# A change to a kernel

A Trainium2 kernel in Tile. Each change is traced through the code before it is run; then its result is given, and at the end why.

## The inputs

From the reference program:

~~~python
D_MODEL = 1024
BATCH = 1
SEQ = 256
DEPTH = 2
N_MIXERS = 2
N_HEADS = 16
HEAD_DIM = D_MODEL // N_HEADS
BLOCK_Q = 128
POOL_WINDOWS = (2, 4, 8, 16)
N_POOL_GROUPS = len(POOL_WINDOWS)
POOL_GROUP = D_MODEL // N_POOL_GROUPS
D_FF = 2816
PLE_DIM = 256
EPS = 1e-6
N_MIXERS_2 = 3
HEAD_DIM_2 = 64
N_HEADS_2 = D_MODEL // HEAD_DIM_2
D_FF_2 = 4 * D_MODEL
ROPE_THETA = 10000.0
NORM_EPS = 1e-6
NEG_INF = -1e30
NSA_KV_GROUPS = 4
NSA_CMP_LEN = 32
NSA_CMP_STRIDE = 16
NSA_CMP_HIDDEN = 4 * HEAD_DIM_2
NSA_SEL_LEN = 64
NSA_TOP_N = 16
NSA_WINDOW = 512
NSA_SEL_QBLOCK = 32
NSA_FORCE_BONUS = 1000.0
FOX_QBLOCK = 128
SWA_KV_HEADS = 2
SWA_WINDOW = 128
BAND_QBLOCK = 128
N_LAYERS_A = len(range(0, DEPTH, N_MIXERS_2))
N_LAYERS_B = len(range(1, DEPTH, N_MIXERS_2))
N_LAYERS_C = len(range(2, DEPTH, N_MIXERS_2))
_drawn_inputs = setup_inputs
def setup_inputs(seed=0):
    out = dict(first_inputs(seed))
    for name, value in second_inputs(seed + 1).items():
        if name != "x":
            out[name + "_2"] = value
    return out
def setup_inputs(seed=0):
    import zlib
    import numpy as np
    out = dict(_drawn_inputs(seed))
    spreads = {}
    factors = {'q_norm': 4.208, 'k_norm': 4.619, 'norm_ple': 5.321}
    for name, (base, spread) in spreads.items():
        noise = np.random.default_rng([zlib.crc32(name.encode()), seed]).standard_normal(out[name].shape)
        drawn = base * np.exp(spread * noise) if base else spread * noise
        out[name] = jnp.asarray(drawn.astype(out[name].dtype))
    for name, factor in factors.items():
        out[name] = (out[name] * factor).astype(out[name].dtype)
    return out
~~~

## The kernel

This version passes the check below. Parts that the changes do not touch are left out, as marked.

~~~python
import math
from contextlib import ExitStack, contextmanager
import numpy as np
import concourse.bass as bass
import concourse.tile as tile
from concourse import mybir
from concourse._compat import with_exitstack
F32 = mybir.dt.float32
F32R = mybir.dt.float32r
BF16 = mybir.dt.bfloat16
I32 = mybir.dt.int32
AF = mybir.ActivationFunctionType
ALU = mybir.AluOpType
AX = mybir.AxisListType
PSUM = bass.MemoryType.PSUM
P = 128
T = 256
D = 1024
# ... lines 19 to 24 left out
DH = 64
H = 16
# ... lines 27 to 29 left out
NCMP = 15
FILL = 36
FILL0 = 20
# ... lines 33 to 40 stand in the diff
    def __init__(self, ctx, tc, d):
        self.tc, self.nc, self.d = tc, tc.nc, d
        pool = lambda name, bufs, **k: ctx.enter_context(tc.tile_pool(name=name, bufs=bufs, **k))
        self.cp = pool("cp", 1)
# ... lines 45 to 49 left out
        self.np = pool("np", 2)
        self.sp = pool("sp", 4)
        self.ps = pool("ps", 1, space=PSUM)
# ... lines 53 to 57 left out
        self.acc, self.nsq = None, 0
        self.marks = [()]
        self.relief = None
# ... lines 61 to 67 stand in the diff
    def restream(self, stream, banks):
        self.streams[stream] = [0] + [f"b{i}" for i in banks]
# ... lines 70 to 74 left out
        return self.ps.tile([P, 512], F32, tag=self.turn(stream), name=stream)
    def slot(self, stream, shape, dt):
        return self.hp.tile(shape, dt, tag=self.turn(stream), name=stream)
    def tmp(self, shape, dt, name):
        return self.tp.tile(shape, dt, tag="t", name=name)
    def gain(self, g, k):
        return self.gains[:, g * KD + k : g * KD + k + 1]
    def const(self, c, n):
        return self.cst[:, c : c + n]
    def setup(self):
        nc, cp = self.nc, self.cp
        self.gains = cp.tile([P, NGAIN * KD], F32, name="gains")
        self.cst = cp.tile([P, NCONST], F32, name="cst")
# ... lines 88 to 94 stand in the diff
        self.load_table(LOGEXP)
# ... lines 96 to 102 stand in the diff
        xv = self.d["xT"].rearrange("p (k t) -> p k t", k=KD)
        raw = self.wr.tile([P, 2048], F32, tag="wr", name="raw0")
        for k in range(0, KD, 2):
            t = cp.tile([P, 2, T], F32, name=f"x{k}")
            nc.sync.dma_start(t, xv[:, k : k + 2])
            nc.sync.dma_start(raw[:, k * 256 : (k + 2) * 256], self.d["ffn1_gu"][0, 0, :, k * 256 : (k + 2) * 256])
            self.x += [t[:, 0], t[:, 1]]
        self.early = raw
    def setup_rest(self):
# ... lines 112 to 119 stand in the diff
        n = ap.shape[-1]
        raw = self.early
        if raw is None:
            raw = self.wr.tile([P, 2048], F32, tag="wr", name=f"{name}_r")
# ... lines 124 to 127 left out
        hi = self.wh.tile([P, 2048], F32R, tag="wh", name=f"{name}_h")
        lo = self.wl.tile([P, 2048], F32R, tag="wl", name=f"{name}_l")
        step = -(-n // parts)
        self.marks.append(self.marks[-1])
        with ExitStack() as st:
            for m in self.waits.pop(len(self.marks), ()) + (self.marks[-4] if len(self.marks) > 3 else ()):
# ... lines 134 to 141 left out
    def mark(self, *ins):
        self.marks[-1] = ins
    def act(self, out, src, func, **k):
        if self.table is None:
            return self.nc.scalar.activation(out, src, func, **k)
        with self.tc.issue_after(self.table.ins):
            self.last_act = self.nc.scalar.activation(out, src, func, **k)
# ... lines 149 to 154 stand in the diff
            with self.tc.issue_after(self.last_act.ins):
                self.table = nc.scalar.preload_act_table_set(name)
    def split(self, hi, lo, src):
        a = self.nc.scalar.activation(hi, src, AF.Copy)
        return a, self.nc.vector.tensor_tensor(lo, src, hi.bitcast(F32), ALU.subtract)
    def mm3(self, out, ah, al, bh, bl, start, stop):
        mm = self.nc.tensor.matmul
        mm(out, ah, bh, start=start, stop=False)
        mm(out, ah, bl, start=False, stop=False)
        mm(out, al, bh, start=False, stop=stop)
    def proj(self, out, w, ncol, m0, m=P):
        hi, lo = w
# ... lines 167 to 170 left out
        hi, lo = w
        ts = slice(t * P, (t + 1) * P)
        mm = self.nc.tensor.matmul
# ... lines 174 to 178 left out
    def rsqrt(self, y, v, t):
        nc = self.nc
        nc.vector.tensor_scalar(y.bitcast(I32), v.bitcast(I32), -0.5, float(0x5F3759DF), op0=ALU.mult, op1=ALU.add)
        self.newton(y, v, t, 3)
    def newton(self, y, v, t, n):
        nc = self.nc
        for _ in range(n):
            nc.vector.tensor_tensor(t, y, y, ALU.mult)
            nc.vector.scalar_tensor_tensor(t, t, -0.5, v, op0=ALU.mult, op1=ALU.mult)
            i = nc.vector.scalar_tensor_tensor(y, t, 1.5, y, op0=ALU.add, op1=ALU.mult)
        return i
    def warm(self, n):
        ps = self.bank("w")
        with ExitStack() as st:
            if self.last_mm is not None:
# ... lines 194 to 215 stand in the diff
            self.last_mm = nc.tensor.matmul(ps[:, :T], self.ones, a, start=i == 0, stop=i == len(self.acc) - 1)
# ... lines 217 to 235 stand in the diff
        for t in range(2):
# ... lines 237 to 250 stand in the diff
        self.mark(hi, lo())
        if g != G_FFN1:
            self.square_acc(self.x[k], self.nc.gpsimd)
# ... lines 254 to 263 left out
        hi, lo = t[:, 0], t[:, 1]
# ... lines 265 to 280 left out
    def ffn(self, gu, down, g_next, first=False):
        nc = self.nc
        self.assign(w=("b", range(8)), hid=("h", range(22)))
# ... lines 284 to 290 stand in the diff
            w = self.wload(gu[i], f"gu{i}", dmas=4 if first and i == 1 else 1)
            if i == 0 and first:
# ... lines 293 to 299 stand in the diff
            t = self.tmp([P, 2, T], F32, "gus")
            for j in range(2):
                ps = self.bank("w")
                self.proj(ps[:, :T], w, 256, j * P)
                nc.vector.tensor_tensor(t[:, j], ps[:, :T], r, ALU.mult)
# ... lines 305 to 314 left out
    def add_x(self, m, ps, s, g_next):
        x = self.x[m]
        self.nc.vector.scalar_tensor_tensor(x, ps[:, :T], s, x, op0=ALU.mult, op1=ALU.add)
        self.done(m, g_next)
    def down(self, w, hid, ks, fin):
        for c in range(D // 256):
            ps = [self.bank("w") for _ in range(2)]
            k0 = 0
            for n in ks:
                hi, lo = self.wload(w[c, :, k0 * 256 : (k0 + n) * 256], "dn")
                for j in range(2):
                    for k in range(n):
                        s = slice(k * 256 + j * P, k * 256 + j * P + P)
                        h = hid[k0 + k]
                        self.mm3(
                            ps[j][:, :T], hi[:, s], lo[:, s], h[:, 0], h[:, 1], k0 + k == 0, k0 + k == len(hid) - 1
                        )
                k0 += n
# ... lines 333 to 346 stand in the diff
            for s in range(2):
                w = self.wload(wqkv[s * 4 + c], f"qk{s}")
                ps = self.bank("w")
                raw = self.slot("raw", [P, 2, 256], F32)
                for t in range(2):
                    self.proj_tok(ps[:, t * 256 : (t + 1) * 256], w, t)
                for t in range(2):
# ... lines 354 to 360 stand in the diff
                self.rsqrt(f[:, 2], f[:, 1], f[:, 3])
                n = self.slot("qkn", [P, 2, 256], F32)
                nc.vector.tensor_tensor(
                    n.rearrange("p t (h e) -> p (t h) e", e=DH),
# ... lines 365 to 368 left out
                pt = self.bank("a")
                for hh in range(2):
                    for t in range(2):
# ... lines 372 to 383 stand in the diff
            for t in range(2):
                self.proj_tok(ps[:, t * 256 : (t + 1) * 256], w, t)
# ... lines 386 to 409 stand in the diff
        a = self.slot("za", [P, 384], F32)
        self.act(a, zz, AF.Abs)
        self.act(a, a, AF.Exp, scale=-1.0)
        l = self.slot("zl", [P, 384], F32)
# ... lines 414 to 422 stand in the diff
        mm(po[r, 0:T], v[:, 0, hs], w[:, 0:256], start=True, stop=False)
        mm(po[r, P:T], v[:, 1, hs], w[:, 256:384], start=False, stop=True)
    def pool_mix(self, win, wgrp, g_next):
        nc = self.nc
        self.assign(
# ... lines 428 to 436 stand in the diff
                ps = self.bank("w")
                self.proj(ps[:, :T], w, 256, j * P)
                u = self.slot("u", [P, 16 + T], F32)
                nc.gpsimd.memset(u[:, :16], 0.0)
                nc.vector.tensor_tensor(u[:, 16:], ps[:, :T], r, ALU.mult)
                eng = nc.gpsimd if j else nc.vector
# ... lines 443 to 466 left out
    def ple(self, pT, wgate, wproj, g_next):
        nc = self.nc
        self.assign(w=("b", range(8)), pp=("h", (0, 1)))
        pr = self.tmp([P, 2, T], F32, "praw")
        nc.sync.dma_start(pr, pT.rearrange("p (k t) -> p k t", k=2))
# ... lines 472 to 478 stand in the diff
            w = self.wload(wgate[c], "pg")
            for j in range(2):
# ... lines 481 to 495 left out
    def post(self, w, hid, ks, g, g_next):
        with self.tc.tile_pool(name="mp", bufs=8) as mp:
            self.post_norm(mp, w, hid, ks, g, g_next)
    def post_norm(self, mp, w, hid, ks, g, g_next):
        nc = self.nc
        self.assign(w=("b", range(8)))
# ... lines 502 to 515 stand in the diff
                for i in range(len(tiles) + 1):
                    for k, done in ((tiles[i : i + 1], False), (tiles[max(i - 1, 0) : i], True)):
                        for k in k:
                            with ExitStack() as st:
                                if last is not None:
# ... lines 521 to 527 stand in the diff
            return
        self.warm(FILL)
# ... lines 530 to 532 left out
        hi, lo, last = {}, {}, None
        with ExitStack() as st:
            for i, k in steps:
                if last is not None:
# ... lines 537 to 543 stand in the diff
                    hi[k], lo[k] = self.norm_hi(k, g_next)
                else:
                    last = lo[k]()
                    st.close()
                    self.mark(hi[k], last)
                    self.square_acc(self.x[k], nc.gpsimd)
# ... lines 550 to 556 stand in the diff
            for j in range(2):
                ps = self.bank("w")
                self.proj(ps[:, :T], w, 256, j * P)
                t = self.tmp([P, 2, T], F32, "ups")
                nc.vector.scalar_tensor_tensor(t[:, 0], ps[:, :T], 0.0, r, op0=ALU.max, op1=ALU.mult)
                h = self.slot("hid2", [P, 2, T], F32R)
                nc.scalar.activation(t[:, 1], t[:, 0], AF.Square)
                self.mark(*self.split(h[:, 0], h[:, 1], t[:, 1]))
                hid.append(h)
        self.post(down, hid, (8, 8, 8, 8), g, g_next)
# ... lines 567 to 573 stand in the diff
        nc.gpsimd.tensor_tensor(t[:, 0], t[:, 0], self.rot[:, R_COS : R_COS + T], ALU.mult)
        nc.vector.tensor_tensor(dst, t[:, 0], t[:, 1], ALU.add)
    def compress(self, i, tok):
        nc = self.nc
        win = self.slot("win", [P, 2, 8, 4 * NCMP], F32)
        for gp in range(2):
            sw = self.bank("c")
# ... lines 581 to 583 left out
            for odd in range(2):
                for par in range(2):
                    src = tok[gp] if odd == par else sws
# ... lines 587 to 589 left out
                    for jh in range(2):
                        (nc.gpsimd if par else nc.vector).tensor_tensor(
                            win[pr, jh, :, g * NCMP : (g + 1) * NCMP],
                            sv[:, :, jh : jh + NCMP],
                            self.pos[pr, i, jh * 8 : (jh + 1) * 8, None].to_broadcast([DH, 8, NCMP]),
                            ALU.add,
                        )
# ... lines 597 to 616 stand in the diff
        y = hT[:, :, : 4 * NCMP]
        self.act(y, x, AF.Exp, scale=-1.0)
# ... lines 619 to 622 left out
    def nsa(self, g, g_next):
        with self.tc.tile_pool(name="nsa", bufs=1) as ap:
            o = self.nsa_heads(ap)
        self.post(self.d["nsa_out"], o, (8,), g, g_next)
    def nsa_heads(self, ap):
# ... lines 628 to 664 stand in the diff
            for j in range(2):
                i = 2 * c + j
                gp, rr = divmod(i, 4)
                ps = self.bank("w")
# ... lines 669 to 675 stand in the diff
        tok = []
        for gp in range(2):
            ps = self.bank("w")
            self.proj(ps[:, :T], w, 256, gp * P)
# ... lines 680 to 684 left out
            tok.append(t)
        toks.append(tok)
    def nsa_keys(self, i, c0, r, kT):
        w = self.wload(self.d["nsa_kv"][i], "ks")
# ... lines 689 to 695 stand in the diff
        v = self.slot("vs", [P, 2, 256], F32)
        for t in range(2):
            self.proj_tok(ps[:, t * 256 : (t + 1) * 256], w, t)
        for t in range(2):
            self.nc.scalar.activation(v[:, t], ps[:, t * 256 : (t + 1) * 256], AF.Copy, scale=rc[:, t : t + 1])
        vv.append(v)
# ... lines 702 to 704 left out
        ps = self.bank("w")
# ... lines 706 to 710 left out
        pt = self.bank("w")
# ... lines 712 to 715 left out
    def compress_keys(self, tok, w2, kT):
        nc = self.nc
        hT = self.compress(0, tok)
        pk = self.bank("c")
        for par in range(2):
            for k in range(2):
                rhs = hT[:, k, : 4 * NCMP].rearrange("p (a b c) -> p a b c", a=2, b=2)[:, :, par]
                nc.tensor.matmul(
                    pk[DH * par : DH * (par + 1), 0 : 2 * NCMP].rearrange("p (a c) -> p a c", a=2),
# ... lines 725 to 731 stand in the diff
        pv = self.bank("c")
        for gg in range(4):
            for k in range(2):
                nc.tensor.matmul(
# ... lines 736 to 763 stand in the diff
            cm = sc[:, 0:288].rearrange("p (t c) -> p t c", t=2)[:, :, 0:16]
            red = nc.vector.tensor_reduce
            red(nmx[:, c : c + 2], cm, axis=AX.X, op=ALU.max, negate=True)
            red(nmx[:, c + 2 : c + 3], sc[:, 16:144], axis=AX.X, op=ALU.max, negate=True)
# ... lines 768 to 787 left out
        for e in range(2):
            h = 4 * (2 * gp + e) + rr
            fv = f[:, 6 * e : 6 * e + 6].rearrange("p (b t) -> p b t", b=3)
            nc.vector.tensor_tensor(fv, fv, gate[:, :, h].rearrange("p t b -> p b t"), ALU.mult)
# ... lines 792 to 809 stand in the diff
                eng.tensor_scalar(p[:, 0:128], p[:, 0:128], f[:, c : c + 1], None, op0=ALU.mult)
                eng.tensor_scalar(p[:, 128:384], p[:, 128:384], f[:, c + 1 : c + 2], None, op0=ALU.mult)
                self.pv(po[rs], p, v, gs, False, last, nc.vector if last else nc.scalar)
        oh = self.slot("on", [P, 2, T], F32R)
        self.split(oh[:, 0], oh[:, 1], po[:, :T])
        return oh
    def pv(self, po, p, v, cols, first, last, eng):
        nc = self.nc
        pt = self.bank("a")
# ... lines 819 to 828 left out
    def fox(self, g, g_next):
        with self.tc.tile_pool(name="fox", bufs=1) as ap:
            o = self.fox_heads(ap)
        self.post(self.d["fox_out"], o, (8,), g, g_next)
# ... lines 833 to 845 stand in the diff
        ps = self.bank("w")
# ... lines 847 to 849 left out
        one = ap.tile([16, T], F32, name="fone")
        cb = ap.tile([P, T], BF16, name="cb")
# ... lines 852 to 855 left out
        self.act(b, b, AF.Ln, bias=1.0)
        nc.vector.scalar_tensor_tensor(b, a, 0.0, b, op0=ALU.min, op1=ALU.subtract)
        nc.gpsimd.memset(one, 1.0)
        nc.vector.tensor_tensor_scan(a, one, b, 0.0, op0=ALU.mult, op1=ALU.add)
        nc.gpsimd.memset(cb, 0.0)
        cp = ap.tile([16, T], BF16, name="cpart")
# ... lines 862 to 866 left out
        sel = ap.tile([P, H], BF16, name="sel")
        nc.vector.tensor_copy(sel, self.const(C_SEL, H))
        nsel = ap.tile([P, H], BF16, name="nsel")
        nc.vector.tensor_scalar(nsel, self.const(C_SEL, H), -1.0, None, op0=ALU.mult)
        o = []
        for c in range(4):
# ... lines 873 to 885 left out
            v = self.slot("fv", [P, 2, 256], F32)
            for t in range(2):
                self.proj_tok(ps[:, t * 256 : (t + 1) * 256], w, t)
            for t in range(2):
# ... lines 890 to 916 stand in the diff
        st = self.sp.tile([P, 6], F32, tag="fst", name="fst")
        p = self.slot("fp", [P, 384], F32)
        for t, sl in ((0, slice(0, 128)), (1, slice(128, 384))):
            nc.vector.tensor_reduce(st[:, t : t + 1], s[:, sl], axis=AX.X, op=ALU.max, negate=True)
            self.act(p[:, sl], s[:, sl], AF.Exp, bias=st[:, t : t + 1], accum_out=st[:, 2 + t : 3 + t])
        nc.vector.reciprocal(st[:, 4:6], st[:, 2:4])
        for t, sl in ((0, slice(0, 128)), (1, slice(128, 384))):
            eng = nc.vector if end else nc.gpsimd
            eng.tensor_scalar(p[:, sl], p[:, sl], st[:, 4 + t : 5 + t], None, op0=ALU.mult)
        hc = h % 4
        self.pv(po[rs], p, v, slice(hc * DH, (hc + 1) * DH), True, True, nc.vector if e else nc.scalar)
# ... lines 928 to 957 left out
def _consts():
# ... lines 959 to 963 left out
    end = np.arange(16)[None, :] * 16 + 31
    for t, o in ((0, C_MC), (1, C_CM1)):
        c[:, o : o + 16] = np.where((end <= i + t * P) & (end < 16 * NCMP + 31), 0, NEG)
    c[:, C_MC + 16 : C_MC + 144] = np.where(j > i, NEG, 0)
    c[:, C_MS : C_MS + P] = np.where(i >= j, NEG, 0)
    for g, w in enumerate(WINS):
        c[:, C_CNT + 16 * g : C_CNT + 16 * (g + 1)] = f(1) / np.minimum(np.arange(16) + 1, w).astype(f)
# ... lines 971 to 976 stand in the diff
    i, j = np.arange(P)[:, None], np.arange(P)[None, :]
    c = np.zeros((P, NROPE), f)
    for m in range(P):
        if m % DH < DH // 2:
# ... lines 981 to 1044 left out
~~~

## The check

Each version is built for the chip and then run in the instruction-level simulator with its race detector on. The run must end, and the outputs must be finite and agree with the reference within bounds. A version can fail by a data race, a semaphore race, a deadlock, NaN or inf, wrong values, a read of memory that it has not written, or a refusal by the build. The simulator fills memory that was never written with NaN and refuses most reads of bytes that still belong to an earlier tile. Tile gives a tile its slot at its first write; tiles of one tag take their slots in the order in which the code first writes them, while other ready work may be reordered; a deadlock over slots is found when the kernel is built.

## Change 1, to the kernel above

~~~diff
--- before.py
+++ after.py
@@ -33,8 +33,8 @@
 LOGEXP = "natural_log_exp_and_others"
 G_FFN1, G_MIX, G_FFN2, G_PLE, G_2, G_POOL = 0, 2, 4, 6, 8, 16
 NGAIN = 17
-C_ID, C_NT, C_MC, C_MS, C_CM1, C_CNT, C_SEL, C_VM = 0, 128, 256, 400, 528, 544, 608, 624
-NCONST = 625
+C_ID, C_NT, C_MC, C_MS, C_CM1, C_CNT, C_SEL, C_VM, C_II = 0, 128, 256, 400, 528, 544, 608, 624, 625
+NCONST = 685
 R_ROT, R_SWAP, R_COS, R_SIN = 0, 128, 256, 512
 NROPE = 768
 class Net:
@@ -61,7 +61,7 @@
         self.waits = {}
         self.last_mm = None
         self.last_hi = None
-        self.table = None
+        self.table, self.loaded = None, None
         self.last_act = None
     def assign(self, **streams):
         self.streams = {k: [0] + [f"{v[0]}{i}" for i in v[1]] for k, v in streams.items()}
@@ -88,7 +88,8 @@
         self.qkg = cp.tile([P, 2], F32, name="qkg")
         self.ident = self.const(C_ID, P)
         self.ones = cp.tile([P, P], F32, name="ones")
-        self.negones = cp.tile([P, P], F32, name="negones")
+        self.nt = cp.tile([P, P], F32R, name="nt")
+        self.negones = cp.tile([P, P], F32R, name="negones")
         self.eps = cp.tile([P, 1], F32, name="eps")
         self.identb = cp.tile([P, P], BF16, name="identb")
         self.maskb = cp.tile([P, 288], BF16, name="maskb")
@@ -96,7 +97,6 @@
         self.fill = cp.tile([P, T], BF16, name="fill")
         nc.gpsimd.memset(self.fill, 1.0)
         nc.gpsimd.memset(self.ones, 1.0)
-        nc.gpsimd.memset(self.negones, -1.0)
         nc.gpsimd.memset(self.eps, EPS)
         nc.scalar.dma_start(self.gains, self.d["gains"])
         self.x = []
@@ -112,8 +112,11 @@
         nc = self.nc
         nc.sync.dma_start(self.cst, self.d["consts"])
         nc.sync.dma_start(self.qkg, self.d["qk_gain"])
-        self.nc.vector.tensor_copy(self.identb, self.ident)
-        self.nc.vector.tensor_copy(self.maskb, self.const(C_MC, 288))
+        nc.vector.tensor_copy(self.identb, self.ident)
+        nc.vector.tensor_copy(self.maskb, self.const(C_MC, 288))
+        nc.vector.tensor_scalar(self.qkg[:, :1], self.qkg[:, :1], DH**-0.5, None, op0=ALU.mult)
+        nc.scalar.activation(self.nt, self.const(C_NT, P), AF.Copy)
+        nc.scalar.activation(self.negones, self.ones, AF.Copy, scale=-1.0)
     def wload(self, ap, name, parts=4, dmas=1):
         nc = self.nc
         eng = nc.gpsimd if self.relief == len(self.marks) else nc.vector
@@ -149,6 +152,9 @@
         return self.last_act
     def load_table(self, name):
         nc = self.nc
+        if name == self.loaded:
+            return
+        self.loaded = name
         if self.last_act is None:
             self.table = nc.scalar.preload_act_table_set(name)
         else:
@@ -194,22 +200,28 @@
                 st.enter_context(self.tc.issue_after(self.last_mm.ins))
             for _ in range(n):
                 self.nc.tensor.matmul(ps[:, :T], self.fill[:, :P], self.fill, start=True, stop=True)
-    def square_acc(self, src, eng, rows=1, tail=0):
+    def square_acc(self, src, eng, rows=1, tail=0, own=False):
         nc = self.nc
         i = self.nsq % KD
         if i == 0:
             self.acc = []
         self.nsq += 1
         apart = i < rows or i >= KD - tail
-        sq = self.np.tile([P, T], F32, tag="acc" if i < rows else "sq", name="sq", bufs=2 if i < rows else 3)
-        self.last_sq = nc.scalar.activation(sq, src, AF.Square)
+        if i >= rows and tail:
+            sq = self.tmp([P, T], F32, "sq")
+        else:
+            sq = self.np.tile([P, T], F32, tag="acc" if i < rows else "sq", name="sq", bufs=2 if i < rows else 3)
+        if own:
+            self.last_sq = eng.tensor_tensor(sq, src, src, ALU.mult)
+        else:
+            self.last_sq = nc.scalar.activation(sq, src, AF.Square)
         if apart:
             self.acc.append(sq)
         else:
             acc = self.acc[i % rows]
             eng.tensor_tensor(acc, acc, sq, ALU.add)
         return self.last_sq
-    def rstd_bc(self, fast=False, hold=None):
+    def rstd_bc(self, hold=None):
         nc = self.nc
         ps = self.bank("n" if "n" in self.streams else "w")
         for i, a in enumerate(self.acc):
@@ -217,19 +229,15 @@
         v = self.np.tile([P, T], F32, tag="nv", name="nv", bufs=1)
         t = self.np.tile([P, T], F32, tag="nt", name="nt", bufs=1)
         r = self.np.tile([P, T], F32, tag="nr", name="nr")
-        if fast:
-            self.act(t, ps[:, :T], AF.Ln, scale=1.0 / D, bias=self.eps)
-            e = self.act(r, t, AF.Exp, scale=-0.5)
+        self.act(t, ps[:, :T], AF.Ln, scale=1.0 / D, bias=self.eps)
+        e = self.act(r, t, AF.Exp, scale=-0.5)
         nc.vector.tensor_scalar(v, ps[:, :T], 1.0 / D, EPS, op0=ALU.mult, op1=ALU.add)
-        if fast:
-            i = self.newton(r, v, t, 1)
-            if hold is not None:
-                for k in range(3):
-                    self.waits[len(self.marks) + hold + k] = (e, i)
-        else:
-            self.rsqrt(r, v, t)
+        i = self.newton(r, v, t, 1)
+        if hold is not None:
+            for k in range(3):
+                self.waits[len(self.marks) + hold + k] = (e, i)
         return r
-    def rstd_col(self, fast=False):
+    def rstd_col(self):
         nc = self.nc
         ps = self.bank("n" if "n" in self.streams else "w")
         (a,) = self.acc
@@ -237,14 +245,10 @@
             nc.tensor.matmul(ps[:, t : t + 1], a[:, t * P : (t + 1) * P], self.ones[:, :1], start=True, stop=True)
         s = self.sp.tile([P, 6], F32, tag="rc", name="rc")
         v, t, r = s[:, 0:2], s[:, 2:4], s[:, 4:6]
-        if fast:
-            self.act(t, ps[:, 0:2], AF.Ln, scale=1.0 / D, bias=self.eps)
-            self.act(r, t, AF.Exp, scale=-0.5)
+        self.act(t, ps[:, 0:2], AF.Ln, scale=1.0 / D, bias=self.eps)
+        self.act(r, t, AF.Exp, scale=-0.5)
         nc.vector.tensor_scalar(v, ps[:, 0:2], 1.0 / D, EPS, op0=ALU.mult, op1=ALU.add)
-        if fast:
-            self.newton(r, v, t, 1)
-        else:
-            self.rsqrt(r, v, t)
+        self.newton(r, v, t, 1)
         return r
     def norm_in(self, k, g):
         hi, lo = self.norm_hi(k, g)
@@ -284,7 +288,7 @@
         if first:
             self.warm(FILL0)
         else:
-            r = self.rstd_bc(True)
+            r = self.rstd_bc()
             self.load_table("silu_and_others")
         hid = []
         for i in range(KF):
@@ -293,7 +297,7 @@
                 with self.tc.issue_after(self.last_hi.ins):
                     for k in range(KD):
                         self.square_acc(self.x[k], nc.vector if k % 2 else nc.gpsimd, 2)
-                r = self.rstd_bc(True)
+                r = self.rstd_bc()
                 self.load_table("silu_and_others")
             if i == 3 and first:
                 self.setup_rest()
@@ -333,14 +337,18 @@
             for j in range(2):
                 fin(c * 2 + j, ps[j])
     def stick(self, wqkv, wo, g_next):
+        with self.tc.tile_pool(name="stick", bufs=1) as ap:
+            o = self.stick_heads(ap, wqkv)
+        self.down(wo, o, (8,), lambda m, ps: self.add_x(m, ps, 1.0, g_next))
+    def stick_heads(self, ap, wqkv):
         nc = self.nc
         self.assign(
             w=("b", range(6)), z=("b", (3, 4, 5)), a=("b", (6,)), o=("b", (7,)), n=("b", (6, 7)),
-            raw=("h", (0, 1)), sqh=("h", (2, 3)), qkn=("h", (4, 5)), qkTs=("h", (6, 7, 8, 9)), v=("h", (10, 11)),
-            za=("h", (12, 13)), zl=("h", (14, 15)), zs=("h", (16, 17)), zw=("h", (18, 19)), os=("h", range(20, 28)),
+            raw=("h", (0, 1)), sqh=("h", (2, 3)), qkn=("h", (4, 5)), qkTs=("h", (6, 7, 8, 9, 32, 33)), v=("h", (10, 11)),
+            za=("h", (12, 13)), zl=("h", (14, 15)), zs=("h", (16, 17)), zw=("h", (18, 19)), zp=("h", (28, 29, 30, 31)), os=("h", range(20, 28)),
         )
         self.load_table(LOGEXP)
-        rc = self.rstd_col(True)
+        rc = self.rstd_col()
         o = []
         for c in range(4):
             qk = []
@@ -354,7 +362,7 @@
                     nc.scalar.activation(raw[:, t], ps[:, t * 256 : (t + 1) * 256], AF.Copy, scale=rc[:, t : t + 1])
                 sq = self.slot("sqh", [P, 8, DH], F32)
                 rawh = raw.rearrange("p t (h e) -> p (t h) e", e=DH)
-                nc.scalar.activation(sq, rawh, AF.Square)
+                nc.gpsimd.tensor_tensor(sq, rawh, rawh, ALU.mult)
                 f = self.sp.tile([P, 4, 8], F32, tag="f", name="f")
                 nc.vector.tensor_reduce(f[:, 0], sq, axis=AX.X, op=ALU.add)
                 nc.vector.tensor_scalar(f[:, 1], f[:, 0], 1.0 / DH, EPS, op0=ALU.mult, op1=ALU.add)
@@ -372,12 +380,19 @@
                         nc.tensor.transpose(
                             pt[:, hh * T + t * P : hh * T + (t + 1) * P], n[:, t, hh * P : (hh + 1) * P], self.ident
                         )
-                tt = self.slot("qkTs", [P, 2, T], F32)
-                nc.vector.tensor_scalar(
-                    tt.rearrange("p a t -> p (a t)"), pt, self.qkg[:, s : s + 1], None if s else DH**-0.5,
-                    op0=ALU.mult, **({} if s else {"op1": ALU.mult}),
-                )
-                qk.append(tt)
+                parts = [self.slot("qkTs", [P, 2, T], F32R) for _ in range(2)]
+                parts += [ap.tile([P, 2, T], F32R, tag="ql", name="ql", bufs=2)] if s == 0 else []
+                for e in range(2):
+                    rs, other = slice(DH * e, DH * (e + 1)), slice(DH * (1 - e), DH * (2 - e))
+                    src, g = pt[rs].rearrange("p (a t) -> p a t", a=2), self.qkg[rs, s : s + 1]
+                    nc.scalar.activation(parts[e][rs], src, AF.Copy, scale=g)
+                    if s == 0:
+                        nc.gpsimd.tensor_copy(parts[e][other], parts[e][rs])
+                    nc.vector.scalar_tensor_tensor(
+                        parts[e][other] if s else parts[2][rs], src, g, parts[e][rs].bitcast(F32),
+                        op0=ALU.mult, op1=ALU.subtract,
+                    )
+                qk.append(parts)
             w = self.wload(wqkv[8 + c], "v")
             ps = self.bank("w")
             v = self.slot("v", [P, 2, 256], F32)
@@ -386,24 +401,27 @@
             for t in range(2):
                 nc.scalar.activation(v[:, t], ps[:, t * 256 : (t + 1) * 256], AF.Copy, scale=rc[:, t : t + 1])
             self.restream("w", (0, 1, 2))
+            if c == 3:
+                self.restream("z", (4, 5, 6, 3))
             for hh in range(2):
                 po = self.bank("o")
                 for e in range(2):
-                    self.stick_head(po, qk[0][:, hh], qk[1][:, hh], v, 2 * hh + e, e)
+                    self.stick_head(po, qk[0][e][:, hh], qk[0][2][:, hh], qk[1][e][:, hh], v, 2 * hh + e, e)
                 oh = self.slot("os", [P, 2, T], F32R)
                 self.split(oh[:, 0], oh[:, 1], po[:, :T])
                 o.append(oh)
-        self.down(wo, o, (8,), lambda m, ps: self.add_x(m, ps, 1.0, g_next))
-    def stick_head(self, po, qT, kT, v, hc, e):
+        return o
+    def stick_head(self, po, qh, ql, ks, v, hc, e):
         nc = self.nc
         mm = nc.tensor.matmul
         r = slice(DH * e, DH * (e + 1))
         ms = self.maskb[:, 144:272]
-        nt = self.const(C_NT, P)
         z = self.bank("z")
         z0, z1 = z[:, 0:256], z[:, 256:384]
-        mm(z0, kT[r, 0:P], qT[r, :], start=True, stop=False)
-        mm(z1, kT[r, P:T], qT[r, P:T], start=False, stop=False)
+        mm(z0, ks[:, 0:P], qh, start=True, stop=False)
+        mm(z0, ks[r, 0:P], ql[r], start=False, stop=False)
+        mm(z1, ks[:, P:T], qh[:, P:T], start=False, stop=False)
+        mm(z1, ks[r, P:T], ql[r, P:T], start=False, stop=False)
         mm(z[:, 0:P], self.identb, ms, start=False, stop=False)
         mm(z1, self.identb, ms, start=False, stop=True)
         zz = z[:, 0:384]
@@ -414,9 +432,12 @@
         self.act(l, a, AF.Ln, bias=1.0)
         sp = self.slot("zs", [P, 384], F32)
         nc.vector.scalar_tensor_tensor(sp, zz, 0.0, l, op0=ALU.max, op1=ALU.add)
-        mm(z0, nt, sp[:, 0:256], start=False, stop=False, skip_group_check=True)
-        mm(z[:, P:T], self.negones, sp[:, 256:384], start=False, stop=False, skip_group_check=True)
-        mm(z1, nt, sp[:, 256:384], start=False, stop=True, skip_group_check=True)
+        parts = [self.slot("zp", [P, 384], F32R) for _ in range(2)]
+        self.split(parts[0], parts[1], sp)
+        for p in parts:
+            mm(zz, self.nt, p, start=False, stop=False, skip_group_check=True)
+        for p in parts:
+            mm(z[:, P:T], self.negones, p[:, 256:384], start=False, stop=p is parts[1], skip_group_check=True)
         w = self.slot("zw", [P, 384], F32)
         self.act(w, zz, AF.Exp)
         hs = slice(hc * DH, (hc + 1) * DH)
@@ -428,9 +449,11 @@
             w=("b", range(8)), u=("h", (0, 1, 2, 13)), pd=("h", (7, 8)), pool=("h", range(9, 13)),
             s0=("h", (3, 4)), s1=("h", (5, 6)),
         )
-        r = self.rstd_bc(True)
+        r = self.rstd_bc()
         wg = self.wload(wgrp, "grp")
         for g in reversed(range(4)):
+            if g == 0:
+                self.relief = len(self.marks)
             w = self.wload(win[g], "pin")
             pl = []
             for j in range(2):
@@ -472,7 +495,7 @@
         pp = [self.slot("pp", [P, 2, T], F32R) for _ in range(2)]
         for k in range(2):
             self.split(pp[k][:, 0], pp[k][:, 1], pr[:, k])
-        r = self.rstd_bc(True)
+        r = self.rstd_bc()
         self.load_table("sigmoid_and_others")
         wp = self.wload(wproj, "wp")
         for c in range(4):
@@ -502,14 +525,19 @@
         m = []
         def fin(i, ps):
             t = mp.tile([P, T], F32, tag="m", name="m")
-            a = self.square_acc(ps[:, :T], nc.vector, tail=2)
-            self.mark(nc.scalar.activation(t, ps[:, :T], AF.Copy, scale=self.gain(g, i)))
+            if i < 4:
+                self.mark(nc.scalar.activation(t, ps[:, :T], AF.Copy))
+                self.square_acc(t, nc.gpsimd, tail=2, own=True)
+            else:
+                a = self.square_acc(ps[:, :T], nc.vector, tail=2)
+                self.mark(nc.scalar.activation(t, ps[:, :T], AF.Copy))
             if i == KD - 1:
+                self.acc.insert(2 if len(ks) == 1 else 1, self.acc.pop(0))
                 self.marks[-2] = (a,)
                 self.relief = len(self.marks) + 1
             m.append(t)
         self.down(w, hid, ks, fin)
-        r = self.rstd_bc(True)
+        r = self.rstd_bc()
         if g_next is None:
             for eng, tiles in ((nc.vector, (0, 1, 2, 4, 5, 7)), (nc.gpsimd, (3, 6))):
                 last = None
@@ -521,7 +549,12 @@
                                     st.enter_context(self.tc.issue_after(last.ins))
                                 if done:
                                     last = eng.tensor_tensor(self.x[k], self.x[k], m[k], ALU.add)
+                                elif eng is nc.vector:
+                                    last = eng.scalar_tensor_tensor(
+                                        m[k], m[k], self.gain(g, k), r, op0=ALU.mult, op1=ALU.mult
+                                    )
                                 else:
+                                    eng.tensor_scalar(m[k], m[k], self.gain(g, k), None, op0=ALU.mult)
                                     last = eng.tensor_tensor(m[k], m[k], r, ALU.mult)
                             if done:
                                 self.done(k, None)
@@ -537,7 +570,9 @@
                     st.close()
                     st.enter_context(self.tc.issue_after(last.ins))
                 if i == 0:
-                    last = nc.vector.tensor_tensor(m[k], m[k], r, ALU.mult)
+                    last = nc.vector.scalar_tensor_tensor(
+                        m[k], m[k], self.gain(g, k), r, op0=ALU.mult, op1=ALU.mult
+                    )
                 elif i == 1:
                     last = nc.vector.tensor_tensor(self.x[k], self.x[k], m[k], ALU.add)
                     st.close()
@@ -550,7 +585,7 @@
     def mlp(self, up, down, g, g_next):
         nc = self.nc
         self.assign(w=("b", range(8)), hid2=("h", range(32)))
-        r = self.rstd_bc(True)
+        r = self.rstd_bc()
         hid = []
         for c in range(KF2 // 2):
             w = self.wload(up[c], "up")
@@ -567,7 +602,7 @@
     def rope(self, dst, ps, r, scale):
         nc = self.nc
         t = self.tmp([P, 2, T], F32, "rope")
-        nc.vector.scalar_tensor_tensor(t[:, 0], ps, scale, r, op0=ALU.mult, op1=ALU.mult)
+        self.mark(nc.vector.scalar_tensor_tensor(t[:, 0], ps, scale, r, op0=ALU.mult, op1=ALU.mult))
         sw = self.bank("rot")
         nc.tensor.matmul(sw[:, :T], self.rot[:, R_ROT : R_ROT + P], t[:, 0], start=True, stop=True)
         nc.vector.tensor_tensor(t[:, 1], sw[:, :T], self.rot[:, R_SIN : R_SIN + T], ALU.mult)
@@ -597,20 +632,23 @@
         ph = self.bank("c")
         for jh in range(2):
             w = self.wload(self.d["cmp_w1"][i, :, jh * 2048 : (jh + 1) * 2048], "cw1")
-            wi = [self.slot("winp", [P, 8, 4 * NCMP], F32R) for _ in range(2)]
-            self.split(wi[0], wi[1], win[:, jh])
             for j in range(8):
+                if j % 4 == 0:
+                    wi = self.slot("winp", [P, 4, 2, 4 * NCMP], F32R)
+                    self.split(wi[:, :, 0], wi[:, :, 1], win[:, jh, j : j + 4])
                 s = slice(j * 256, (j + 1) * 256)
-                o, st, en = ph[: 4 * NCMP, :256], jh == 0 and j == 0, jh == 1 and j == 7
-                nc.tensor.matmul(o, wi[0][:, j], w[0][:, s], start=st, stop=False)
-                nc.tensor.matmul(o, wi[0][:, j], w[1][:, s], start=False, stop=False)
-                nc.tensor.matmul(o, wi[1][:, j], w[0][:, s], start=False, stop=en)
-        h = self.tmp([P, 256], F32, "cmpa")[: 4 * NCMP]
-        nc.scalar.activation(h, ph[: 4 * NCMP, :256], AF.Copy)
+                st, en = jh == 0 and j == 0, jh == 1 and j == 7
+                both = wi[:, j % 4].rearrange("p i c -> p (i c)")
+                pair = [(8 * NCMP, both, w[0]), (4 * NCMP, wi[:, j % 4, 0], w[1])]
+                for q, (n, lhs, rhs) in enumerate(reversed(pair) if en else pair):
+                    nc.tensor.matmul(ph[:n, :256], lhs, rhs[:, s], start=st and q == 0, stop=en and q == 1)
+        h = self.tmp([P, 256], F32, "cmpa")[: 8 * NCMP]
+        nc.scalar.activation(h, ph[: 8 * NCMP, :256], AF.Copy)
         pt = self.bank("c")
         for k in range(2):
-            nc.tensor.transpose(
-                pt[:, k * 64 : k * 64 + 4 * NCMP], h[:, k * P : (k + 1) * P], self.ident[: 4 * NCMP, : 4 * NCMP]
+            nc.tensor.matmul(
+                pt[:, k * 64 : k * 64 + 4 * NCMP], h[:, k * P : (k + 1) * P], self.const(C_II, 4 * NCMP)[: 8 * NCMP],
+                start=True, stop=True,
             )
         hT = self.np.tile([P, 2, 64], F32, tag="hT", name="hT")
         x = pt[:, :128].rearrange("p (k c) -> p k c", k=2)[:, :, : 4 * NCMP]
@@ -628,37 +666,39 @@
         nc, d = self.nc, self.d
         self.assign(
             w=("b", (0, 1, 3, 4)), rot=("b", (2,)), z=("b", (3, 4, 5)), a=("b", (6,)), o=("b", (7,)), c=("b", (5, 6)), n=("b", (6, 7)),
-            win=("h", (0, 1)), winp=("h", (2, 3, 4, 5)), tok=("h", range(8, 12)), vs=("h", (6, 7)), on=("h", range(8, 16)), qT=("h", (16, 17)),
+            win=("h", (0, 1)), winp=("h", (2, 3, 4, 5)), tok=("h", range(8, 12)), keys=("h", range(12, 16)), vs=("h", (6, 7)), on=("h", range(8, 16)), qT=("h", (16, 17)), qs=("h", (4, 5)),
             pw=("h", (18, 19, 0)), pc=("h", (20, 21, 1)), cT=("h", (22,)), pTs=("h", (23, 2, 3)),
         )
         mm = nc.tensor.matmul
         self.load_table(LOGEXP)
-        r = self.rstd_bc(True, 4)
-        rc = self.rstd_col(True)
+        r = self.rstd_bc(4)
+        rc = self.rstd_col()
         self.rot = ap.tile([P, NROPE], F32, name="rot")
         nc.sync.dma_start(self.rot, d["rope"])
         self.pos = ap.tile([P, 2, 16], F32, name="pos")
         nc.sync.dma_start(self.pos, d["cmp_pos"].rearrange("p (i j) -> p i j", i=2))
         w2 = ap.tile([P, 2, 2, DH], F32, name="w2")
         nc.sync.dma_start(w2, d["cmp_w2"].rearrange("p (i k e) -> p i k e", i=2, k=2))
-        kT = [ap.tile([P, 528], F32, name=f"kT{gp}") for gp in range(2)]
-        vc = ap.tile([16, 4, DH], F32, name="vc")
-        for gp in range(2):
-            nc.gpsimd.memset(kT[gp][:, 271:272], 0.0)
+        kT = [self.cp.tile([P, 528], F32R, tag=f"xp{i}", name=f"kT{i}") for i in range(6)]
+        vc = ap.tile([P, 4, DH], F32, name="vc")
+        tcms = [ap.tile([P, 2, 2, 32], F32, name=f"tcm{i}") for i in range(2)]
+        for t in tcms:
+            nc.gpsimd.memset(t, 0.0)
         gate = ap.tile([P, 2, H, 3], F32, name="gateT")
         vv, toks = [], []
         self.nsa_tok(0, r, toks)
         self.nsa_tok(1, r, toks)
+        self.nsa_vals(4, rc, vv)
+        self.compress_keys(toks[0], w2, kT)
         self.nsa_keys(2, 272, r, kT)
-        self.compress_keys(toks[0], w2, kT)
         self.nsa_keys(3, 0, r, kT)
-        self.nsa_vals(4, rc, vv)
         self.compress_vals(toks[1], w2, vc)
         self.nsa_vals(5, rc, vv)
         self.nsa_gate(r, gate)
         self.restream("w", (0, 1))
         self.streams["rot"] = self.streams["w"]
-        self.restream("z", (2, 3, 4, 5))
+        self.restream("z", (2, 3, 4))
+        self.restream("a", (5, 6))
         o = []
         for c in range(4):
             w = self.wload(d["nsa_q"][c], "q")
@@ -669,7 +709,12 @@
                 self.proj(ps[:, :T], w, 256, j * P)
                 qT = self.slot("qT", [P, T], F32)
                 self.rope(qT, ps[:, :T], r, DH**-0.5)
-                o.append(self.nsa_pair(gp, rr, qT, kT[gp], vv, vc, gate, i == 7))
+                qs = self.slot("qs", [P, 2, T], F32R)
+                for e in range(2):
+                    rs, other = slice(DH * e, DH * (e + 1)), slice(DH * (1 - e), DH * (2 - e))
+                    nc.scalar.activation(qs[rs, e], qT[rs], AF.Copy)
+                    nc.vector.tensor_tensor(qs[other, e], qT[rs], qs[rs, e].bitcast(F32), ALU.subtract)
+                o.append(self.nsa_pair(gp, rr, qs, kT, vv, vc, tcms[i % 2], gate, i == 7))
         return o
     def nsa_tok(self, i, r, toks):
         w = self.wload(self.d["nsa_kv"][i], "kc")
@@ -689,7 +734,18 @@
         for gp in range(2):
             ps = self.bank("w")
             self.proj(ps[:, :T], w, 256, gp * P)
-            self.rope(kT[gp][:, c0 : c0 + T], ps[:, :T], r, 1.0)
+            t = self.slot("keys", [P, T], F32)
+            self.rope(t, ps[:, :T], r, 1.0)
+            self.put_keys(kT, gp, c0, T, t)
+    def put_keys(self, kT, gp, c0, n, src):
+        nc = self.nc
+        c = slice(c0, c0 + n)
+        for e in range(2):
+            rs, other = slice(DH * e, DH * (e + 1)), slice(DH * (1 - e), DH * (2 - e))
+            hi = kT[2 * gp + e]
+            nc.scalar.activation(hi[rs, c], src[rs], AF.Copy)
+            nc.vector.tensor_tensor(kT[4 + gp][rs, c], src[rs], hi[rs, c].bitcast(F32), ALU.subtract)
+            nc.gpsimd.tensor_copy(hi[other, c], hi[rs, c])
     def nsa_vals(self, i, rc, vv):
         w = self.wload(self.d["nsa_kv"][i], "vs")
         ps = self.bank("w")
@@ -725,7 +781,10 @@
                     w2[:, 0, k], rhs, start=k == 0, stop=k == 1,
                 )
         for gp in range(2):
-            nc.vector.tensor_copy(kT[gp][:, 256 : 256 + NCMP], pk[:, gp * NCMP : (gp + 1) * NCMP])
+            t = self.sp.tile([P, 16], F32, tag="kc", name="kc")
+            nc.gpsimd.memset(t[:, NCMP:], 0.0)
+            nc.vector.tensor_copy(t[:, :NCMP], pk[:, gp * NCMP : (gp + 1) * NCMP])
+            self.put_keys(kT, gp, 256, 16, t)
     def compress_vals(self, tok, w2, vc):
         nc = self.nc
         hT = self.compress(1, tok)
@@ -736,28 +795,32 @@
                     pv[:NCMP, gg * DH : (gg + 1) * DH], hT[:, k, gg * NCMP : (gg + 1) * NCMP], w2[:, 1, k],
                     start=k == 0, stop=k == 1,
                 )
-        nc.vector.tensor_copy(vc[:NCMP].rearrange("p g e -> p (g e)"), pv[:NCMP, : 4 * DH])
-    def nsa_pair(self, gp, rr, qT, kT, vv, vc, gate, end):
+        for i in range(4):
+            nc.scalar.activation(vc[32 * i : 32 * i + NCMP].rearrange("p g e -> p (g e)"), pv[:NCMP, : 4 * DH], AF.Copy)
+    def nsa_pair(self, gp, rr, qs, kT, vv, vc, pad, gate, end):
         nc = self.nc
         mm = nc.tensor.matmul
         mc = self.maskb[:, 16:144]
         po = self.bank("o")
         st = self.sp.tile([P, 4, 12], F32, tag="st", name="st")
         nmx, sm, f = st[:, 0], st[:, 1], st[:, 2]
-        tcm = self.np.tile([P, 2, 2, 16], F32, tag="tcm", name="tcm")
+        tcm = pad[:, :, :, :16]
         pw, pc = [], []
         for e in range(2):
-            q = qT[DH * e : DH * (e + 1)]
-            k = kT[DH * e : DH * (e + 1)]
+            rs = slice(DH * e, DH * (e + 1))
             sw = self.bank("z")
             sc = self.bank("z")
-            mm(sw[:, 0:128], q[:, 0:P], k[:, 0:128], start=True, stop=False)
+            def score(out, t, c0, c1):
+                ts = slice(t * P, (t + 1) * P)
+                mm(out, qs[:, e, ts], kT[2 * gp + e][:, c0:c1], start=True, stop=False)
+                mm(out, qs[rs, e, ts], kT[4 + gp][rs, c0:c1], start=False, stop=False)
+            score(sw[:, 0:128], 0, 0, 128)
             mm(sw[:, 0:128], self.identb, mc, start=False, stop=True)
-            mm(sw[:, 128:384], q[:, P:T], k[:, 0:256], start=True, stop=False)
+            score(sw[:, 128:384], 1, 0, 256)
             mm(sw[:, 256:384], self.identb, mc, start=False, stop=True)
-            mm(sc[:, 0:144], q[:, 0:P], k[:, 256:400], start=True, stop=False)
+            score(sc[:, 0:144], 0, 256, 400)
             mm(sc[:, 0:144], self.identb, self.maskb[:, 0:144], start=False, stop=True)
-            mm(sc[:, 144:416], q[:, P:T], k[:, 256:528], start=True, stop=False)
+            score(sc[:, 144:416], 1, 256, 528)
             mm(sc[:, 144:160], self.identb, self.maskb[:, 272:288], start=False, stop=False)
             mm(sc[:, 288:416], self.identb, mc, start=False, stop=True)
             c = 6 * e
@@ -792,18 +855,18 @@
         fc = f.rearrange("p (e c) -> p e c", e=2)[:, :, 0:2]
         nc.vector.tensor_tensor(tcm, tcm, fc[:, :, :, None].to_broadcast([P, 2, 2, 16]), ALU.mult)
         if end:
-            self.restream("a", (6, 2, 3))
+            self.restream("a", (5, 6, 2))
         ptc = self.bank("a")
-        for e in range(2):
-            for t in range(2):
-                nc.tensor.transpose(ptc[:16, (2 * e + t) * P : (2 * e + t + 1) * P], tcm[:, e, t], self.ident)
-        cT = self.slot("cT", [P, 512], F32)
-        nc.scalar.activation(cT[:16], ptc[:16], AF.Copy)
+        nc.tensor.transpose(ptc[:, :P], pad.rearrange("p e t c -> p (e t c)"), self.ident)
+        cT = self.slot("cT", [P, P], F32)
+        nc.scalar.activation(cT, ptc[:, :P], AF.Copy)
         for e in range(2):
             g = 2 * gp + e
             rs = slice(DH * e, DH * (e + 1))
             gs = slice(DH * g, DH * (g + 1))
-            mm(po[rs, 0:T], vc[:NCMP, g], cT[:NCMP, e * T : (e + 1) * T], start=True, stop=False)
+            for t in range(2):
+                cs = slice(32 * (2 * e + t), 32 * (2 * e + t) + NCMP)
+                mm(po[rs, t * P : (t + 1) * P], vc[cs, g], cT[cs], start=t == 0, stop=False)
             for p, n, v, last in ((pc[e], 2, vv[0], False), (pw[e], 4, vv[1], True)):
                 c = 6 * e + n
                 eng = nc.vector if end and e else nc.gpsimd
@@ -833,13 +896,13 @@
     def fox_heads(self, ap):
         nc, d = self.nc, self.d
         self.assign(
-            w=("b", range(6)), z=("b", (3, 4, 5)), a=("b", (6,)), o=("b", (7,)), n=("b", (6, 7)),
+            w=("b", range(6)), z=("b", (3, 4)), a=("b", (5, 6)), o=("b", (7,)), n=("b", (6, 7)),
             fqk=("h", range(6)), fv=("h", (6, 7, 8)), fp=("h", range(9, 13)), pTs=("h", range(13, 17)),
-            fon=("h", range(17, 25)),
+            fon=("h", range(17, 25)), fsk=("h", (25, 26, 27, 28)), fkl=("h", (29, 30, 31)),
         )
         self.load_table(LOGEXP)
-        r = self.rstd_bc(True)
-        rc = self.rstd_col(True)
+        r = self.rstd_bc()
+        rc = self.rstd_col()
         bf = ap.tile([16, 1], F32, name="bf")
         nc.sync.dma_start(bf, d["fox_b"])
         w = self.wload(d["fox_f"], "fl")
@@ -890,27 +953,34 @@
                 nc.scalar.activation(v[:, t], ps[:, t * 256 : (t + 1) * 256], AF.Copy, scale=rc[:, t : t + 1])
             self.restream("w", (0, 1, 2))
             for j in range(2):
+                qs = [self.slot("fsk", [P, 2, T], F32R) for _ in range(2)]
+                kl = self.slot("fkl", [P, T], F32R)
+                for e in range(2):
+                    rs, other = slice(DH * e, DH * (e + 1)), slice(DH * (1 - e), DH * (2 - e))
+                    for i, lo in ((0, qs[e][other, 0]), (1, kl[rs])):
+                        src, hi = qk[i][rs, j], qs[e][rs, i]
+                        nc.scalar.activation(hi, src, AF.Copy)
+                        nc.vector.tensor_tensor(lo, src, hi.bitcast(F32), ALU.subtract)
+                    nc.scalar.activation(qs[e][other, 1], qk[1][rs, j], AF.Copy)
                 po = self.bank("o")
                 for e in range(2):
                     h = 4 * c + 2 * j + e
-                    if h == H - 2:
-                        self.restream("a", (6, 2))
-                    self.fox_head(po, qk[0][:, j], qk[1][:, j], v, h, e, cb, sel, nsel, h == H - 1)
+                    self.fox_head(po, qs[e], kl, v, h, e, cb, sel, nsel, h == H - 1)
                 oh = self.slot("fon", [P, 2, T], F32R)
                 self.split(oh[:, 0], oh[:, 1], po[:, :T])
                 o.append(oh)
         return o
-    def fox_head(self, po, qT, kT, v, h, e, cb, sel, nsel, end):
+    def fox_head(self, po, qk, kl, v, h, e, cb, sel, nsel, end):
         nc = self.nc
         mm = nc.tensor.matmul
         rs = slice(DH * e, DH * (e + 1))
-        q, k = qT[rs], kT[rs]
         mc = self.maskb[:, 16:144]
         s = self.bank("z")
         for o, t, n in ((0, 0, 128), (128, 1, 256)):
             out = s[:, o : o + n]
             ts = slice(t * P, (t + 1) * P)
-            mm(out, q[:, ts], k[:, 0:n], start=True, stop=False)
+            mm(out, qk[:, 0, ts], qk[:, 1, 0:n], start=True, stop=False)
+            mm(out, qk[rs, 0, ts], kl[rs, 0:n], start=False, stop=False)
             mm(out, nsel[:80, h : h + 1].to_broadcast([80, P]), cb[:80, 0:n], start=False, stop=False)
             mm(out, cb[:80, ts], sel[:80, h : h + 1].to_broadcast([80, n]), start=False, stop=False)
             mm(out[:, n - P : n], self.identb, mc, start=False, stop=True)
@@ -971,6 +1041,7 @@
     for k in range(3):
         c[32 * k : 32 * k + 16, C_SEL : C_SEL + 16] = np.eye(16)
     c[:, C_VM] = np.arange(P) >= 31
+    c[: 8 * NCMP, C_II : C_II + 4 * NCMP] = np.tile(np.eye(4 * NCMP), (2, 1))
     return c
 def _rope():
     f = np.float32
~~~

### Trace

1. The hunks, in order.
- Constants and `setup`: `C_II` (60 columns), `loaded`, F32R tiles `nt` and `negones`; the `negones` memset is dropped.
- `setup_rest`: scales `qkg[:, :1]` by 1/8, writes `nt` and `negones`.
- `load_table`: skips a repeated name.
- `square_acc`: `own` path; `sq` from tag `t` when `tail` is set.
- `rstd_bc`, `rstd_col` and callers: `fast` removed.
- `stick`: pool `stick` (tag `ql`), slots h28-h33, hi/lo scores, F32R suffix sums, z on banks 4, 5, 6, 3 at c=3.
- `pool_mix`: `relief`.
- `post_norm`: gain moved to the scaling step, `acc` reordered.
- `rope`: a mark.
- `compress`: `wi` [P,4,2,60], `ph[:120]`, a matmul by `C_II`.
- `nsa_heads`: six `kT` in `cp` (tags `xp0`-`xp5`), `vc` [P,4,64], `tcms`, streams `keys`, `qs`; z = banks 2-4, a = banks 5, 6.
- `put_keys`, `compress_keys`, `compress_vals`: writers of `kT` and `vc`.
- `nsa_pair`: split scores, one transpose, two matmuls into `po` (bank 7).
- fox: `fsk`, `fkl`, split scores. `_consts`: `C_II`.

2. Setup. `setup_rest` is called at `i == 3 and first`, so `qkg` is scaled once, and the old `DH**-0.5` in `stick` is gone. `nt` and `negones` are written there and first read in `stick_head`. `C_II` ends at 625+60 = 685 = `NCONST`.

3. `post_norm`. For i=0, `sq` has tag `acc`; i=1..5 are added into it; i=6, 7 are appended. `acc` = [a0, s6, s7] becomes [s6, a0, s7] or [s6, s7, a0]. `start=i == 0` goes by position, so the sum is unchanged. `a` is bound in the `else` arm, which i=7 takes. For i<4 GpSimd squares `t`, an SBUF tile, never `ps`. Each of the three scaling paths applies `gain(g, k)` once.

4. `stick` scores. For s=0, e=0: ScalarE writes q-hi to `parts[0][0:64]`, GpSimd copies it to [64:128], VectorE writes q-lo to `parts[2][0:64]`; e=1 fills `parts[2][64:128]`. For s=1: k-hi in `rs`, k-lo in `other`. The 128-row matmul gives khi·qhi + klo·qhi, and `mm(z0, ks[r, 0:P], ql[r])` adds khi·qlo. The SBUF inputs `g` and `parts[e][rs]` of the VectorE op start on one partition. Four of six `qkTs` slots serve each c, and their readers need nothing from a later c.

5. `stick` written-bits. `mm(z0, ..., start=True)` clears the bank's bits and writes columns 0-255. The first `z1` matmul finds columns 256-383 clear and overwrites; the rest add. `mm(zz, self.nt, p)` covers the old two `nt` matmuls in 384 columns. Each 64-row matmul stands between 128-row matmuls, and both 64-row matmuls of a head use the same rows `r`, so no two row tiles of one mode meet in z.

6. `compress`. `wi` is 4·2·60·4 = 1920 bytes. At jh=0, j=0, `start` falls on the 120-row output: rows 0-59 get winhi·whi, rows 60-119 winlo·whi. The 60-row matmul adds winhi·wlo to rows 0-59. At jh=1, j=7 the order is reversed and `stop` falls on the 120-row one. `C_II[:120]` is two stacked identities, so the next matmul transposes and sums both halves. All 120 rows that `h` reads were written.

7. Writers of `kT`. `put_keys` covers columns 256-271 (`t[:, 15:]` memset, `t[:, :15]` copied), 272-527 and 0-255. `hi[rs]` and `hi[other]` fill `kT[0..3]`; the two e trips fill `kT[4 + gp]`. `score` reads up to column 528, all written. `qs[:, e]` holds q-hi in `rs` and q-lo in `other`, against k-hi in both halves, and the second matmul adds qhi·klo. `vv` still receives 4, then 5. Whether another tile uses the tags `xp0`-`xp5` is decided in lines left out. The readers of `sw` and `sc`, which must free one of three z banks for the fourth tile of a pair, are also left out.

8. `pad` and `cT`. The memset zeroes all of `tcms`; `tcm` touches c = 0..15 only. The transpose puts (e, t, c) on partition 32·(2e+t)+c. `vc` is copied to partitions 0-14, 32-46, 64-78, 96-110, which are the `cs` ranges. Values and coverage agree.

9. The new pair of matmuls:
`mm(po[rs, t * P : (t + 1) * P], vc[cs, g], cT[cs], start=t == 0, stop=False)`
- e=0, t=0: operands on partitions 0-14, output `po[0:64, 0:128]`.
- e=0, t=1: operands on 32-46, output `po[0:64, 128:256]`.
- e=1: operands on 64-78, then 96-110, outputs `po[64:128, 0:128]` and `po[64:128, 128:256]`.

Are the starts legal? The Trainium skill, "TensorE: Matmul & The Clock Gate", allows tile positions at 0, 32, 64 and 96, taken from the operands' start partition. It also states that small-K matmuls in distinct row groups run concurrently, starting about 4 ns apart. So t=0 and t=1 are two row tiles of one mode.

Are the written-bits right? t=0 clears bank 7 on the quadrants of `rs`; t=1 overwrites columns 128-255; `pv` then adds. The arithmetic holds.

Do the writes collide? Both target bank 7 and the same two quadrants, with 128 fp32 columns each. The Trainium skill, "PSUM — Partial Sum Buffer", states that different row tiles may not access one bank together, that software must synchronise them, and that such writes into one bank × quadrant raise a collision. Disjoint columns do not help.

Does anything order them? The loop over t issues them back to back. Both need `cT` and `vc`, which are ready once t=0 may start, so t=1 has no wait of its own. Tile gives two TensorE instructions queue order only, and that does not separate row tiles writing one PSUM tile. The old code had one matmul per e, on rows 0-14. The conflict arises at i=0, e=0 and on every later trip.

10. Fox. `qs[e][:, 0]` is q-hi in `rs` and q-lo in `other`; `qs[e][:, 1]` is k-hi in both halves; `kl[rs]` is k-lo, complete after both e trips. The products match step 7. One 64-row matmul per group, always on `rs`, sits between taller ones. Slots h25-h31 overlap no other fox stream.

11. Remaining. `relief` moves one `wload` to GpSimd. The skipped `load_table` leaves the same set active. SBUF grows by h32, h33, `ql`, `nt` and perhaps the `kT` tags, but the pool sizes are left out and no total can be formed.

12. Weighing. The unordered row-tile writes into `po` in step 9 follow from printed lines and occur on every schedule, first in `nsa_pair` at i=0. A build-time deadlock over the `xp` tags or z banks, or a refusal for space, would come earlier, but each depends on lines left out and is only possible. The forecast is a PSUM bank conflict between the t=0 and t=1 matmuls into bank 7.

Verdict before the run: it fails with a data race (chance of passing: 30 in 100).

### Result

The version failed with a data race.

~~~text
PsumBankConflict: PSUM bank conflict (core 0): PE WRITE(o_13383) and the earlier PE WRITE(o_13383) both use PSUM bank 3, partitions 0-31, and nothing orders them: the earlier instruction is PE instruction #8664 and engine PE is only synchronized with PE instructions through #8656. PSUM collision: two Tensor Engine matmuls from different row tiles (stationary operands at SBUF partitions 0 and 32, tiling mode 32x64) write the same PSUM bank quadrant (partitions 0-63 and 0-63) without ordering. The PE array runs different row tiles of one tiling mode concurrently; on trn2 this is NRT error 1004 (PSUM_COLLISION) at 4 or more fp32 columns per matmul and silently wrong sums at 1-2 columns.
Prior Instruction I-13449 :  PE Matmult wait:S[Activation_49]>=1277 out=[dt.float32@o_13383_set:[[512, 64], [1, 128]]] in=[dt.float32@cT_13447_set:[[128, 15], [1, 128]], dt.float32@vc_12585_set:[[256, 15], [1, 64]]] start_tensor_calc=True stop_tensor_calc=False tile_size=(32, 64) tile_position=(0, 0) 
Current Instruction I-13450 :  PE Matmult out=[dt.float32@o_13383_set+128:[[512, 64], [1, 128]]] in=[dt.float32@cT_13447_set+4096:[[128, 15], [1, 128]], dt.float32@vc_12585_set+8192:[[256, 15], [1, 64]]] start_tensor_calc=False stop_tensor_calc=False tile_size=(32, 64) tile_position=(32, 0) 
~~~

## Trying a fix

Step 9 found it: matmuls I-13449 and I-13450 are its t=0 and t=1, operands at partitions 0 and 32, both into `po`, whose bank the message numbers 3. A repair must start both t blocks on one partition, so one matmul per e covers 256 columns.

~~~diff
--- before.py
+++ after.py
@@ -796,5 +796,5 @@
                     start=k == 0, stop=k == 1,
                 )
-        for i in range(4):
+        for i in (0, 2):
             nc.scalar.activation(vc[32 * i : 32 * i + NCMP].rearrange("p g e -> p (g e)"), pv[:NCMP, : 4 * DH], AF.Copy)
     def nsa_pair(self, gp, rr, qs, kT, vv, vc, pad, gate, end):
@@ -859,13 +859,14 @@
         ptc = self.bank("a")
         nc.tensor.transpose(ptc[:, :P], pad.rearrange("p e t c -> p (e t c)"), self.ident)
-        cT = self.slot("cT", [P, P], F32)
-        nc.scalar.activation(cT, ptc[:, :P], AF.Copy)
+        cT = self.slot("cT", [P, T], F32)
+        nc.scalar.activation(cT[:, :P], ptc[:, :P], AF.Copy)
+        for e in range(2):
+            nc.scalar.activation(cT[DH * e : DH * e + 16, P:T], ptc[DH * e + 32 : DH * e + 48, :P], AF.Copy)
         for e in range(2):
             g = 2 * gp + e
             rs = slice(DH * e, DH * (e + 1))
             gs = slice(DH * g, DH * (g + 1))
-            for t in range(2):
-                cs = slice(32 * (2 * e + t), 32 * (2 * e + t) + NCMP)
-                mm(po[rs, t * P : (t + 1) * P], vc[cs, g], cT[cs], start=t == 0, stop=False)
+            cs = slice(DH * e, DH * e + NCMP)
+            mm(po[rs, 0:T], vc[cs, g], cT[cs], start=True, stop=False)
             for p, n, v, last in ((pc[e], 2, vv[0], False), (pw[e], 4, vv[1], True)):
                 c = 6 * e + n
~~~

Each e now has one short matmul, on row tile 0 or 64, and the two write different quadrants, so neither meets the other in a bank quadrant. The single transpose stays; two small copies bring the t=1 rows down by 32 partitions. `cT` grows from 512 to 1024 bytes in tag h22, which `hid2` and `os` already size at 2048. The remaining risk is a later fault, in the split scores or fox, hidden by this early stop. Chance of passing: 83 in 100.

The patched version passed the check.

The run confirms that the patched version passes the whole check; it was not run on a chip. The patch cures the fault: the t=1 row tile is gone, not merely ordered. "A repair must start both t blocks on one partition" is too strong: separate banks, or ordering between the two writes, would also do. It gives up the direct use of all four `vc` blocks and adds two ScalarE copies; the single transpose stays. No other printed place needs mending.

## Why change 1 failed

The rule stands in the message and in the Trainium skill, "PSUM — Partial Sum Buffer": different row tiles may not write one bank × quadrant at once, and software must synchronise them. Before the change both input operands of this product started at partition 0, with one matmul per e.

A chip would be harmed (not run): the message gives error 1004 at 4 or more fp32 columns per matmul, and these write 128.

The trace in hindsight. Step 9 decided it: it named the two row tiles and their shared quadrants, and its finding that t=1 has no wait of its own is borne out by the message.

Steps 1, 9 and 12 say "bank 7"; `b7` is the pool tag, and the message places `po` in another PSUM bank. The other bank numbers in step 1 are tag numbers as well. The argument is unaffected.

Steps 7, 11 and 12 left doubts resting on left-out lines: the `xp0`-`xp5` tags, three z banks for four tiles, and SBUF space. The failing version was built, so none of them stopped the build, and the patched version keeps all three as they were and passes. Step 11's list of what grows is not complete: `cst` gains 60 fp32 columns, and the two `tcms` tiles are wider than the `tcm` tiles they replace. Step 9's "every later trip" was not shown by the failing run, which reports one pair of matmuls. The trace named no second fault, and the patched version shows none.

To carry over. When a change packs small-K matmul operands at start partitions 0, 32, 64 and 96, list each matmul's row tile with its output bank and quadrants. Two row tiles of one tiling mode writing one bank × quadrant with only queue order between them collide, even on disjoint columns.
